# A change to a kernel

A Trainium2 kernel in Tile for eight cores. Each change is traced through the code before it is run; then its result is given, and at the end why.

## The inputs

From the reference program:

~~~python
D_MODEL = 1024
BATCH = 1
SEQ = 128
DEPTH = 2
DEC_BATCH = 1
DEC_SEQ = 256
PAST_LEN = 128
GRID_W = 64
HEAD_DIM = 64
D_ATT = D_MODEL // 2
D_CMLP = D_MODEL // 4
D_CONV = D_MODEL - D_ATT - D_CMLP
D_MIX = D_ATT + D_CMLP + D_CONV
H_ATT = D_ATT // HEAD_DIM
H_CMLP = D_CMLP // HEAD_DIM
CHUNK = 128
CONV_W = 3
NA_KH = 8
NA_KW = 16
NA_QB = 16
NA_KB = 32
D_IN = 3 * D_ATT + 2 * D_CMLP + 3 * D_CONV
D_FF = 2816
N_EXPERTS = 8
TOP_K = 2
N_MOD = 6
EPS = 1e-6
NEG_INF = -1e30
N_DENSE = (DEPTH + 1) // 2
N_MOE = DEPTH // 2
kernel_name = "hybrid_natten_gmlp_shortconv_dit_step"
_drawn_inputs = setup_float32
def setup_float32(seed: int = 0) -> dict:
    key = jax.random.key(0)
    ks = jax.random.split(key, 24)
    nrm = lambda k, shape, s: jax.random.normal(k, shape, jnp.float32) * s
    cache_shape = (DEC_BATCH, DEPTH, PAST_LEN, H_ATT, HEAD_DIM)
    return {
        'x_prompt': nrm(ks[0], (BATCH, SEQ, D_MODEL), 1.0),
        'x_sample': nrm(ks[1], (DEC_BATCH, DEC_SEQ, D_MODEL), 1.0),
        'cache_k': nrm(ks[2], cache_shape, 1.0),
        'cache_v': nrm(ks[3], cache_shape, 1.0),
        'c': nrm(ks[4], (DEC_BATCH, D_MODEL), 1.0),
        'c_ctx': nrm(ks[5], (D_MODEL,), 1.0),
        'w_ada': nrm(ks[6], (DEPTH, D_MODEL, N_MOD * D_MODEL), 0.5 * D_MODEL ** -0.5),
        'b_ada': nrm(ks[7], (DEPTH, N_MOD * D_MODEL), 0.01),
        'norm_g': 1.0 + nrm(ks[8], (DEPTH, 4, D_MODEL), 0.01),
        'w_in': nrm(ks[9], (DEPTH, D_MODEL, D_IN), D_MODEL ** -0.5),
        'w_out': nrm(ks[10], (DEPTH, D_MIX, D_MODEL), D_MIX ** -0.5),
        'rpb': nrm(ks[11], (DEPTH, H_ATT, 2 * NA_KH - 1, 2 * NA_KW - 1), 0.1),
        'g_v': 1.0 + nrm(ks[12], (DEPTH, D_CMLP), 0.01),
        'w_s': nrm(ks[13], (DEPTH, H_CMLP, CHUNK, CHUNK), CHUNK ** -0.5),
        'b_s': 1.0 + nrm(ks[14], (DEPTH, H_CMLP, CHUNK), 0.01),
        'w_conv': nrm(ks[15], (DEPTH, D_CONV, CONV_W), CONV_W ** -0.5),
        'w_ffn_gu': nrm(ks[16], (N_DENSE, D_MODEL, 2 * D_FF), D_MODEL ** -0.5),
        'w_ffn_d': nrm(ks[17], (N_DENSE, D_FF, D_MODEL), D_FF ** -0.5),
        'w_router': nrm(ks[18], (N_MOE, D_MODEL, N_EXPERTS), D_MODEL ** -0.5),
        'w_moe_gu': nrm(ks[19], (N_MOE, N_EXPERTS, D_MODEL, 2 * D_FF), D_MODEL ** -0.5),
        'w_moe_d': nrm(ks[20], (N_MOE, N_EXPERTS, D_FF, D_MODEL), D_FF ** -0.5),
    }
def setup_float32(seed=0):
    import zlib
    import numpy as np
    out = dict(_drawn_inputs(seed))
    spreads = {}
    factors = {'rpb': 200.0,
     'g_v': 141.561,
     'b_s': 200.0,
     'cache_k': 8.0,
     'cache_v': 5.527,
     'norm_g': 2.875}
    for name, (base, spread) in spreads.items():
        noise = np.random.default_rng([zlib.crc32(name.encode()), seed]).standard_normal(out[name].shape)
        drawn = base * np.exp(spread * noise) if base else spread * noise
        out[name] = __import__('jax').numpy.asarray(drawn.astype(out[name].dtype))
    for name, factor in factors.items():
        out[name] = (out[name] * factor).astype(out[name].dtype)
    return out
def setup_inputs():
    return {k: jnp.asarray(v).astype(jnp.bfloat16) for k, v in setup_float32(0).items()}
~~~

## The kernel

This version passes the check below. Parts that the changes do not touch are left out, as marked.

~~~python
import numpy as np
import ml_dtypes
import concourse.bass as bass
from concourse import mybir
BF = mybir.dt.bfloat16
F32 = mybir.dt.float32
I32 = mybir.dt.int32
ALU = mybir.AluOpType
AF = mybir.ActivationFunctionType
AX = mybir.AxisListType
GROUPS = [list(range(8))]
ALL = ("core_a", "core_b", "hbm")
PAIR = ("core_a", "core_b")
EPS = 1e-6
def input_shard_spec():
    return {
        "cache_k": (None, None, None, ALL, None),
        "cache_v": (None, None, None, ALL, None),
        "c": (None, ALL),
        "c_ctx": (ALL,),
        "w_ada": (None, ALL, None),
        "rpb": (None, ALL, None, None),
        "g_v": (None, ALL),
        "w_s": (None, PAIR, None, None),
        "b_s": (None, PAIR, None),
        "w_conv": (None, ALL, None),
        "w_ffn_d": (None, ALL, None),
        "w_moe_gu": (None, ALL, None, None),
        "w_moe_d": (None, ALL, None, None),
    }
def _window_mask():
    c = np.arange(64)
    start = np.clip(c - 8, 0, 48)
    valid = (c[None, :] >= start[:, None]) & (c[None, :] < start[:, None] + 16)
    m = np.where(valid, 0.0, -1e30).astype(np.float32)
    return np.tile(m, (2, 4)).astype(ml_dtypes.bfloat16)
def kernel(tc, ins, outs):
    nc = tc.nc
    V, S, G, T, SP = nc.vector, nc.scalar, nc.gpsimd, nc.tensor, nc.sync
    W = 384
    SYNC = mybir.DependencyInfo(mybir.DependencyClass.Sync, mybir.DependencyReason.DATA)
    ident_d = nc.inline_tensor(np.eye(128).astype(ml_dtypes.bfloat16))
    mask_d = nc.inline_tensor(_window_mask())
    tri_d = nc.inline_tensor(np.triu(np.ones((128, 128)), 1).astype(ml_dtypes.bfloat16))
    iota_d = nc.inline_tensor(np.tile(np.arange(1, W + 1), (128, 1)).astype(np.float16))
    scr = [nc.dram_tensor(f"toep{l}", [64, 7, 128], BF) for l in range(2)]
    pid = SP.partition_id()
    with (
        tc.manual_schedule(),
        tc.sbuf_pool(name="keep", bufs=1) as keep,
        tc.sbuf_pool(name="ring", bufs=18) as ring,
        tc.sbuf_pool(name="tmp", bufs=2) as tmp,
        tc.psum_pool(name="ps", bufs=8) as psum_main,
    ):
        psp = [psum_main]
        def ps(shape, dt=F32):
            n = int(np.prod(shape[1:]))
            full = psp[0].tile([128, 512 if dt == F32 else 1024], dt, name="ps", tag="ps")
            v = full[: shape[0], :n]
            if len(shape) == 3:
                v = v.rearrange("p (a b) -> p a b", a=shape[1])
            elif len(shape) == 4:
                v = v.rearrange("p (a b c) -> p a b c", a=shape[1], b=shape[2])
            return v
        def kt(shape, dt, name, tag=None):
            return keep.tile(shape, dt, name=name, tag=tag or name)
        hall = kt([128, 8, 8, 48], BF, "hall")
        rows = kt([128, 3, 1024], BF, "rows")
        grecv = kt([128, 3, 2], BF, "grecv")
        frecv = kt([128, 8, 384], BF, "frecv")
# ... lines 71 to 81 left out
        ones = wide[:, 0:128]
# ... lines 83 to 92 left out
        def table(func):
            S.activation(dmy[:, 1:2], dmy[:, 0:1], func)
        craw = kt([128, 2], BF, "craw")
        S.dma_start(out=craw[:, 0:1], in_=ins["c_ctx"][:].rearrange("(p o) -> p o", o=1))
        table(AF.Silu)
        wada = {}
        def load_ada(l, j):
            t = ring.tile([128, 2048], BF, name="w", tag="w")
            d = SP.dma_start(out=t[:], in_=ins["w_ada"][l, :, j * 2048:(j + 1) * 2048])
            wada[l, j] = t
            return d
        load_ada(0, 0)
        SP.dma_start(out=craw[:, 1:2], in_=ins["c"][0, :].rearrange("(p o) -> p o", o=1))
        csil = kt([128, 2], F32, "csil")
        S.activation(csil[:], craw[:], AF.Silu)
        ident = kt([128, 128], BF, "ident")
        stg1 = kt([96, 128], BF, "stg1", tag="stg1")
        xr = kt([128, 3, 1024], BF, "xr", tag="b0")
        SP.dma_start(out=xr[:, 0, :], in_=ins["x_prompt"][0])
        for t in range(2):
            SP.dma_start(out=xr[:, 1 + t, :], in_=ins["x_sample"][0, 128 * t:128 * t + 128, :])
        stg2 = kt([64, 128], BF, "stg2")
        SP.dma_start(out=ident[:], in_=ident_d[:, :])
        SP.dma_start(out=stg1[:], in_=ins["b_ada"][:, :].rearrange("l (n p) -> (l n) p", p=128))
        SP.dma_start(out=stg2[:], in_=ins["norm_g"][:, :, :].rearrange("l f (n p) -> (l f n) p", p=128))
        for l in range(2):
            SP.dma_start(out=pad[:, l, :, 48:79],
                         in_=ins["rpb"][l, 0:1, 4:11, :].broadcast_to([64, 7, 31]))
        def after(dma, send):
            tc.add_manual_dep(dma.ins, send, SYNC, reason="keep the DMA engines free for the exchange")
        def load_win(l, dep, mid=lambda: None):
            t = tmp.tile([128, 8, 352], BF, name="win", tag="win", bufs=1)
            w = ins["w_in"]
            offs = [(1024, 64, 256), (1792, 32, 320), (0, 64, 0), (512, 64, 64), (1536, 32, 128), (2048, 32, 160),
                    (2304, 32, 192), (2560, 32, 224)]
            for i, (src, n, dst) in enumerate(offs):
                d = SP.dma_start(out=t[:, :, dst:dst + n],
                                 in_=w[l, :, bass.ds(pid * n + src, n)].rearrange("(k p) c -> p k c", p=128))
                if i == 0 and dep:
                    after(d, dep)
                if i == 3:
                    mid()
            return t
        def load_wout(l, dep=None):
            ts = []
            w = ins["w_out"]
            for j in range(4):
                t = ring.tile([128, 2, 1024], BF, name="w", tag="w")
                d = SP.dma_start(out=t[0:64], in_=w[l, 128 * j:128 * j + 128, :].rearrange("(r p) n -> p r n", p=64))
                if j == 0 and dep:
                    after(d, dep)
                SP.dma_start(out=t[64:96], in_=w[l, 512 + 64 * j:512 + 64 * j + 64, :].rearrange("(r p) n -> p r n", p=32))
                SP.dma_start(out=t[96:128], in_=w[l, 768 + 64 * j:768 + 64 * j + 64, :].rearrange("(r p) n -> p r n", p=32))
                ts.append(t)
            return ts
        moe_w = []
        def load_moe(n, dep=None):
            for i in range(n):
                j = len(moe_w)
                if j < 22:
                    c = (j // 2) * 256 + (j % 2) * 2816
                    t = ring.tile([128, 8, 256], BF, name="w", tag="w")
                    d = SP.dma_start(out=t[:], in_=ins["w_moe_gu"][0, 0, :, c:c + 256].rearrange("(k p) c -> p k c", p=128))
                else:
                    t = ring.tile([128, 2, 1024], BF, name="w", tag="w")
                    d = SP.dma_start(out=t[:], in_=ins["w_moe_d"][0, 0, (j - 22) * 256:(j - 21) * 256, :].rearrange("(k p) n -> p k n", p=128))
                if i == 0 and dep:
                    after(d, dep)
                moe_w.append(t)
        wsr = kt([128, 2, 128], BF, "wsr")
        ckr = kt([128, 2, 64], BF, "ckr")
        cv2 = kt([128, 2, 64], BF, "cv2")
        cv = [cv2[:, l, :] for l in range(2)]
# ... lines 166 to 172 left out
        toep = [[toep2[:, l, t, :] for t in range(2)] for l in range(2)]
        tri = kt([128, 128], BF, "tri")
        iot = kt([128, W], mybir.dt.float16, "iot")
        wrr = kt([128, 8, 8], BF, "wrr")
        xo = kt([48, 1024], BF, "xo", tag="rsend")
        def load_toep(l):
            for h in range(2):
                for t in range(2):
                    src = bass.AP(scr[l], (3 - 2 * t - h) * 128 + 63, [[7 * 128 - 1, 64], [128, 4], [1, 64]])
                    SP.dma_start(out=toep2[h * 64:h * 64 + 64, l, t, :].rearrange("p (a b) -> p a b", a=4), in_=src)
        def load_params_a():
            for l in range(2):
                SP.dma_start(out=scr[l][:, :, :], in_=pad[:, l])
            SP.dma_start(out=ckr[:], in_=ins["cache_k"][0, :, :, 0, :].rearrange("l t d -> t l d"))
            SP.dma_start(out=mask[:], in_=mask_d[:, :])
        def load_params_b():
            load_toep(0)
            load_ada(0, 1)
            SP.dma_start(out=wcv[:], in_=ins["w_conv"][:, :, :].rearrange("l c j -> c l j"))
            SP.dma_start(out=wsr[:], in_=ins["w_s"][:, 0].rearrange("l p q -> p l q"))
            SP.dma_start(out=gvb2[:], in_=ins["g_v"][:, :].unsqueeze(0).broadcast_to([128, 2, 32]))
            load_ada(0, 2)
            SP.dma_start(out=cv2[:], in_=ins["cache_v"][0, :, :, 0, :].rearrange("l t d -> t l d"))
            for l in range(2):
                SP.dma_start(out=bsr2[:, l, :].rearrange("p (c q) -> p c q", c=3), in_=ins["b_s"][l, 0:1, :].unsqueeze(1).broadcast_to([1, 3, 128]))
            SP.dma_start(out=xo[0:16, :], in_=ins["x_prompt"][0, bass.ds(pid * 16, 16), :])
            SP.dma_start(out=xo[16:48, :], in_=ins["x_sample"][0, bass.ds(pid * 32, 32), :])
        def load_moe_params():
            SP.dma_start(out=tri[:], in_=tri_d[:, :])
            SP.dma_start(out=iot[:], in_=iota_d[:, :])
            SP.dma_start(out=wrr[:], in_=ins["w_router"][0].rearrange("(k p) e -> p k e", p=128))
        def warm(n):
            p = ps([128, 512])
            for _ in range(n):
                T.matmul(p, lhsT=ones, rhs=wide[:], start=True, stop=True)
        with tc.collective(replica_groups=GROUPS, shared_outs=[b[:] for b in shared], sems=24) as cc:
            semi = iter(range(24))
            def send(dst, src, pat, kind="repeat"):
                sem = cc.sems[next(semi)]
                inc = cc.remote_dma_broadcast_einops(dst, src, remote_sem=sem, **{kind: pat})
                cc.wait_inc(sem, inc, acquire=[dst])
                return cc.last_trigger.ins.name
# ... lines 215 to 219 left out
            def ada_part(l, j, msend, off):
                p = ps([128, 16, 4])
                w = wada[l, j]
                for n in range(16):
                    T.matmul(p[:, n, :], lhsT=w[:, n * 128:(n + 1) * 128], rhs=chl[:], start=True, stop=True)
                V.tensor_reduce(msend[:, off:off + 32].rearrange("p (n s) -> p n s", s=2),
                                p.rearrange("p n (h s) -> p n s h", h=2), AX.X, ALU.add)
            def ada_sum(l, i0, i1, recv):
                n = (i1 - i0) * 16
                mv = mod[l][:, i0:i1].rearrange("p i d s -> p (i d s)")
                V.tensor_reduce(mv, recv[:].rearrange("p r f -> p f r"), AX.X, ALU.add)
                bv = bT[:, l * 48 + i0 * 8:l * 48 + i1 * 8]
                V.tensor_tensor(mod[l][:, i0:i1].rearrange("p i d s -> p (i d) s"),
                                mod[l][:, i0:i1].rearrange("p i d s -> p (i d) s"),
                                bv.unsqueeze(2).broadcast_to([128, n // 2, 2]), ALU.add)
# ... lines 235 to 257 left out
            def rsqrt_mean(out, in_, scale, n):
                t = tmp.tile([128, 3], F32, name="rsm", tag="rsm")
                V.tensor_scalar(t[:in_.shape[0], :n], in_, scale, EPS, ALU.mult, ALU.add)
                G.tensor_tensor(out, t[:in_.shape[0], :n], mhalf[:in_.shape[0], :n], ALU.pow)
# ... lines 262 to 267 left out
            def gb(l, f):
                return gT[:, l, f, :].unsqueeze(2).broadcast_to([128, 8, 2])
# ... lines 270 to 275 left out
            def pxk(k):
                return pxn[k // 2][:, k % 2, :] if k < 6 else pxn[k - 3][:, 0, :]
# ... lines 278 to 295 left out
            def trans_k(l):
                p = ps([64, 128], BF)
                T.transpose(p, ckr[:, l, :], ident[:])
                V.tensor_copy(kcT[l][:], p)
            def trans_w(l):
                p = ps([128, 128], BF)
                T.transpose(p, wsr[:, l, :], ident[:])
                V.tensor_copy(wsT[l][:], p)
            def conv_diag(l):
                for j in range(3):
                    V.tensor_scalar(dw[l][:, j, :], ident[0:32, 0:32], wcf[:, l, j:j + 1], None, ALU.mult)
            def mix_params(l):
                V.scalar_tensor_tensor(Af[l][:], mod[l][:, 4], 1.0, gb(l, 2), ALU.add, ALU.mult)
                V.tensor_tensor(Gm[l][:], mod[l][:, 2], gb(l, 1), ALU.mult)
                V.tensor_tensor(Gf[l][:], mod[l][:, 5], gb(l, 3), ALU.mult)
            def split(fn):
                for s, a, b in ((0, 0, 16), (1, 16, 48)):
                    fn(s, slice(a, b))
            def mulvec(out, in_, vec):
                split(lambda s, c: V.tensor_tensor(out[:, :, c], in_[:, :, c], vec[:, :, s:s + 1].broadcast_to([128, 8, c.stop - c.start]), ALU.mult))
            def sum_sq(src):
                sq = tmp.tile([128, 8, 48], BF, name="sq", tag="sq", bufs=1)
                S.activation(sq[:], src, AF.Square)
                pc = ps([48, 1])
                for k in range(8):
                    T.matmul(pc, lhsT=sq[:, k, :], rhs=onem[:], start=k == 0, stop=k == 7)
                return pc
            def spread(pc):
                r = tmp.tile([48, 1], F32, name="rr", tag="rr")
                rsqrt_mean(r[:], pc, 1.0, 1)
                dg = tmp.tile([48, 48], F32, name="dgr", tag="dgr")
                V.tensor_scalar(dg[:], identf, r[:], None, ALU.mult)
                pr = ps([128, 48])
                T.matmul(pr, lhsT=ones_f[:], rhs=dg[:], start=True, stop=True)
                return pr.unsqueeze(1).broadcast_to([128, 8, 48])
            def residual(y, Gvec):
                pc = sum_sq(y)
                warm(3)
                yg = tmp.tile([128, 8, 48], F32, name="e0", tag="e0")
                mulvec(yg, y, Gvec)
                r = spread(pc)
                warm(4)
                V.tensor_tensor(yg[:], yg[:], r, ALU.mult)
                V.tensor_tensor(xT[:], xT[:], yg[:], ALU.add)
            def prenorm(Avec, shvec, out, nwarm=0):
                pc = sum_sq(xT[:])
                warm(3)
                xa = tmp.tile([128, 8, 48], F32, name="e0", tag="e0")
                mulvec(xa, xT, Avec)
                r = spread(pc)
                if nwarm:
                    warm(nwarm)
                V.tensor_tensor(xa[:], xa[:], r, ALU.mult)
                split(lambda s, c: V.tensor_tensor(out[:, :, c], xa[:, :, c], shvec[:, :, s:s + 1].broadcast_to([128, 8, c.stop - c.start]), ALU.add))
            def blk(ap, off, n):
                return ap[:, off:off + n].rearrange("p (r t) -> p r t", r=8)
            nat = ((0, 16, 0, 128, 1), (16, 48, 128, 256, 131))
            def mixer(l, h, win, wo, hooks):
# ... lines 354 to 368 left out
                vmT = tmp.tile([32, 384], F32, name="vmT", tag="vmT", bufs=1)
                V.tensor_copy(vmT[:], pV[64:96])
                vT = tmp.tile([64, 384], BF, name="vT", tag="vT", bufs=1)
# ... lines 372 to 379 left out
                gvm = tmp.tile([128, 3, 32], F32, name="gvm", tag="gvm")
                kT = tmp.tile([64, 384], BF, name="kT", tag="kT", bufs=1)
                qT = tmp.tile([64, 384], BF, name="qT", tag="qT", bufs=1)
# ... lines 383 to 385 left out
                sqv = tmp.tile([128, 3, 32], F32, name="sqv", tag="sqv")
# ... lines 387 to 393 left out
                uG = tmp.tile([32, 384], F32, name="uG", tag="uG", bufs=1)
                S.activation(uG[:], pB[0:32], AF.Gelu_apprx_tanh)
                table(AF.Exp)
                cgs = tmp.tile([32, 384], F32, name="cgs", tag="cgs", bufs=1)
# ... lines 398 to 401 left out
                vr = tmp.tile([128, 3, 64], BF, name="vr", tag="vr", bufs=1)
# ... lines 403 to 417 left out
                rv = tmp.tile([128, 3], F32, name="rv", tag="rv")
                gvg = tmp.tile([128, 3, 32], F32, name="gvg", tag="gvg")
                for i, (pS, nk, vals, off) in enumerate(jobs):
                    nm = tmp.tile([128, 1], F32, name="nm", tag=f"nm{i}")
                    V.tensor_reduce(nm[:], pS, AX.X, ALU.max, negate=True)
                    P.append(tmp.tile([128, nk * 128], BF, name="P", tag=f"P{i}", bufs=1))
                    sm.append(tmp.tile([128, 1], F32, name="sm", tag=f"sm{i}"))
                    S.activation(P[i][:], pS, AF.Exp, bias=nm[:], accum_out=sm[i][:])
                    if i == 0:
                        st = tmp.tile([128, 3], F32, name="st", tag="st")
# ... lines 428 to 430 left out
                vmf = tmp.tile([128, 3, 32], F32, name="vmf", tag="vmf")
                G.tensor_tensor(vmf[:], gvg[:], rv[:].unsqueeze(2).broadcast_to([128, 3, 32]), ALU.mult)
                vmh = tmp.tile([128, 3, 32], BF, name="vmh", tag="vmh")
                G.tensor_copy(vmh[:], vmf[:])
                vml = tmp.tile([128, 3, 32], BF, name="vml", tag="vml")
# ... lines 436 to 439 left out
                bgs = tmp.tile([32, 384], F32, name="bgs", tag="bgs", bufs=1)
                S.copy(bgs[:], pB[32:64])
                for i in range(3):
                    rs.append(tmp.tile([128, 1], F32, name="rs", tag=f"rs{i}"))
                    dg.append(tmp.tile([128, 128], BF, name="dg", tag=f"dg{i}", bufs=1))
# ... lines 445 to 452 left out
                for i, (pS, nk, vals, off) in enumerate(jobs):
# ... lines 454 to 456 left out
                    PT.append(tmp.tile([128, nk, 128], BF, name="PT", tag=f"PT{i}", bufs=1))
# ... lines 458 to 465 left out
                oT = tmp.tile([128, 8, 48], BF, name="oT", tag="oT", bufs=1)
# ... lines 467 to 491 left out
            def send_f(n):
                a, b = {3: (0, 4), 6: (4, 7), 7: (7, 8)}[n]
                return send(frecv[:].rearrange("p r (k t) -> p r k t", k=8)[:, :, a:b, :], fs[:, :, a:b, :], "R p S k t -> S p R k t", "rearrange")
            def reduce_f():
                pF = ps([128, 384])
                for a, b in ((0, 192), (192, 336), (336, 384)):
                    for r in range(8):
                        T.matmul(pF[:, a:b], lhsT=ident[:], rhs=frecv[:, r, a:b], start=r == 0, stop=r == 7)
                return pF.rearrange("p (k t) -> p k t", k=8)
            wts = {}
            def l0_ssr(e):
                wts["wo0"] = load_wout(0, e)
                wo0.extend(wts["wo0"])
            def l0_o(e):
# ... lines 506 to 509 left out
                for j in range(4):
                    t = ring.tile([128, 2, 704], BF, name="w", tag="w")
# ... lines 512 to 518 left out
                t = ring.tile([128, 2, 1024], BF, name="w", tag="w")
                (SP.dma_start(out=t[:], in_=ins["w_ffn_d"][0, 0:256, :].rearrange("(k p) n -> p k n", p=128)))
                wfd.append(t)
                t = ring.tile([128, 2, 1024], BF, name="w", tag="w")
# ... lines 523 to 551 left out
            aT = tmp.tile([128, 3, 384], BF, name="aTf", tag="aTf", bufs=1)
            for f in range(3):
                m = 128 if f < 2 else 96
                pg = ps([128, 8, 48])
                pu = ps([128, 8, 48])
                for k in range(8):
                    T.matmul(pg[:m], lhsT=wgu[k // 2][:, k % 2, f * 128:f * 128 + m], rhs=hall[:, :, k, :], start=k == 0, stop=k == 7)
                for k in range(8):
                    T.matmul(pu[:m], lhsT=wgu[k // 2][:, k % 2, 352 + f * 128:352 + f * 128 + m], rhs=hall[:, :, k, :], start=k == 0, stop=k == 7)
                g = tmp.tile([128, 384], F32, name="g", tag="g")
                S.activation(g[:m], pg[:m].rearrange("p a b -> p (a b)"), AF.Silu)
                V.tensor_tensor(aT[:m, f, :], g[:m], pu[:m].rearrange("p a b -> p (a b)"), ALU.mult)
            table(AF.Gelu_apprx_tanh)
            for j in range(3):
                ada_part(1, j, m2s, 32 * j)
            send(m2r[:], m2s[:], "R p f -> S p R f")
            for n in range(8):
                p = ps([128, 8, 48])
                for f in range(3):
                    m = 128 if f < 2 else 96
                    T.matmul(p, lhsT=wfd[f // 2][:m, f % 2, n * 128:(n + 1) * 128], rhs=aT[:m, f, :], start=f == 0, stop=f == 2)
                (V.tensor_copy if n % 2 else S.copy)(fs[:, :, n, :], p)
                if n in (3, 6, 7):
                    e = send_f(n)
            wo1.extend(load_wout(1, e))
            ada_sum(1, 0, 6, m2r)
            V.scalar_tensor_tensor(Am[1][:], mod[1][:, 1], 1.0, gb(1, 0), ALU.add, ALU.mult)
            mix_params(1)
            warm(9)
# ... lines 581 to 587 left out
            def l1_ssr(e):
                load_moe(5, e)
            def l1_o(e):
                load_moe(7, e)
                V.tensor_copy(wrf[:], wrr[:])
                for s_, a, b in ((0, 0, 16), (1, 16, 48)):
                    G.tensor_copy(shb[:, :, a:b], mod[1][:, 3, :, s_:s_ + 1].broadcast_to([128, 8, b - a]))
                p = ps([48, 8])
                for k in range(8):
                    T.matmul(p, lhsT=shb[:, k, :], rhs=wrf[:, k, :], start=k == 0, stop=k == 7)
                V.tensor_copy(ctab[:], p)
            mixer(1, lambda k, s: hall[:, :, k, 16:48] if s else hall[:, :, k, 0:16], win1, wo1, {"ssr": l1_ssr, "o": l1_o})
            pus = [ps([128, 512]) for i in range(3)]
            gts = [kt([128, W], F32, f"gt{i}") for i in range(3)]
            for i in range(3):
                G.memset(gts[i][:], 0.0)
                S.copy(pus[i][:, 0:W], gts[i][:])
            xa = tmp.tile([128, 8, 48], F32, name="e0", tag="e0")
            pc = sum_sq(xT[:])
            mulvec(xa, xT, Af[1])
            pL = ps([48, 8])
            for k in range(8):
                T.matmul(pL, lhsT=xa[:, k, :], rhs=wrf[:, k, :], start=k == 0, stop=k == 7)
            warm(1)
            r = tmp.tile([48, 1], F32, name="rr", tag="rr")
            rsqrt_mean(r[:], pc, 1.0, 1)
            dg = tmp.tile([48, 48], F32, name="dgr", tag="dgr")
            V.tensor_scalar(dg[:], identf, r[:], None, ALU.mult)
            pr = ps([128, 48])
            T.matmul(pr, lhsT=ones_f[:], rhs=dg[:], start=True, stop=True)
            warm(2)
            lg = tmp.tile([48, 8], F32, name="lg", tag="lg")
            V.scalar_tensor_tensor(lg[:], pL, r[:], ctab[:], ALU.mult, ALU.add)
            top = tmp.tile([48, 8], F32, name="top", tag="top")
            V.max(top[:], lg[:])
            V.tensor_tensor(xa[:], xa[:], pr.unsqueeze(1).broadcast_to([128, 8, 48]), ALU.mult)
            nm1 = tmp.tile([48, 1], F32, name="nm1", tag="nm1")
            V.tensor_scalar(nm1[:], top[:, 0:1], -1.0, None, ALU.mult)
            hb = kt([128, 8, 48], BF, "hb")
            V.tensor_tensor(hb[:], xa[:], shb[:], ALU.add)
            ex = tmp.tile([48, 8], F32, name="ex", tag="ex")
            S.activation(ex[:], lg[:], AF.Exp, bias=nm1[:])
            rsend = kt([48, 1024], BF, "rsend", tag="rsend")
            gsend = kt([48, 8, 2], BF, "gsend")
            p = ps([48, 1024], BF)
            for k in range(8):
                T.transpose(p[:, k * 128:(k + 1) * 128], hb[:, k, :], ident[:])
            sel = tmp.tile([48, 8], F32, name="sel", tag="sel")
            den = tmp.tile([48, 1], F32, name="den", tag="den")
            V.scalar_tensor_tensor(sel[:], lg[:], top[:, 1:2], ex[:], ALU.is_ge, ALU.mult, accum_out=den[:])
            V.reciprocal(den[:], den[:])
            V.tensor_scalar(gsend[:, :, 0], sel[:], den[:], None, ALU.mult)
            V.scalar_tensor_tensor(gsend[:, :, 1], sel[:], den[:], gsend[:, :, 0], ALU.mult, ALU.subtract)
            S.copy(rsend[:, 0:448], p[:, 0:448])
            V.tensor_copy(rsend[:, 448:1024], p[:, 448:1024])
            table(AF.Silu)
            warm(8)
            sem = cc.sems[next(semi)]
            inc = 0
            for b in range(3):
                inc += cc.remote_dma_broadcast_einops(grecv[:, b, :], gsend[16 * b:16 * b + 16], remote_sem=sem, rearrange="R p S f -> S (R p) f")
            cc.wait_inc(sem, inc, acquire=[grecv[:]])
            def send_rows(src):
                for b in range(3):
                    sem = cc.sems[next(semi)]
                    inc = cc.remote_dma_broadcast_einops(rows[:, b, :], src[16 * b:16 * b + 16, :], remote_sem=sem, repeat="R p f -> S (R p) f")
                    cc.wait_inc(sem, inc, acquire=[rows[:, b, :]])
            sem = cc.sems[next(semi)]
            inc = 0
            for b in range(3):
                inc += cc.remote_dma_broadcast_einops(rows[:, b, :], rsend[16 * b:16 * b + 16, :], remote_sem=sem, repeat="R p f -> S (R p) f")
            cc.wait_inc(sem, inc, acquire=[rows[:]])
            load_moe(33 - len(moe_w), cc.last_trigger.ins.name)
            for l in range(2):
                SP.dma_start(out=outs[2][0, l].rearrange("t h d -> t h d"), in_=kvr[l][:, :, 0:64])
                SP.dma_start(out=outs[3][0, l].rearrange("t h d -> t h d"), in_=kvr[l][:, :, 64:128])
            m01 = kt([128, 3], BF, "m01")
            V.tensor_scalar(m01[:], grecv[:, :, 0], 0.0, None, ALU.is_gt)
            pP = ps([128, 4])
            for b in range(3):
                T.matmul(pP[0:1, 3:4], lhsT=ones[:, 0:1], rhs=m01[:, b:b + 1], start=b == 0, stop=b == 2)
            for b in range(3):
                for c in range(b):
                    T.matmul(pP[:, b:b + 1], lhsT=ones, rhs=m01[:, c:c + 1], start=c == 0, stop=False)
                T.matmul(pP[:, b:b + 1], lhsT=tri[:], rhs=m01[:, b:b + 1], start=b == 0, stop=True)
            cnt = kt([1, 1], I32, "cnt")
            V.tensor_scalar(cnt[:], pP[0:1, 3:4], 1.0, None, ALU.max)
            q1 = kt([128, 3], F32, "q1")
            V.scalar_tensor_tensor(q1[:], pP[:, 0:3], 1.0, m01[:], ALU.add, ALU.mult)
            oneh = kt([128, 3, W], BF, "oneh", tag="b1")
            for r in range(3):
                V.tensor_scalar(oneh[:, r, :], iot[:], q1[:, r:r + 1], None, ALU.is_equal)
            wid = kt([1, 2], I32, "wid")
            for c in range(2):
                V.tensor_scalar(wid[:, c:c + 1], pP[0:1, 3:4], 128.0 * (c + 1), 383.0, ALU.is_gt, ALU.mult)
            V.tensor_scalar(wid[:], wid[:], 1.0, None, ALU.add)
            for eng in (T, S, V):
                n = eng.value_load(cnt[0:1, 0:1], min_val=1, max_val=W)
                eng.move_shape([eng.shape_register(0)], [[(1, n), (0, 1), (0, 1), (0, 1)]])
            def dy(eng, ap, reg=0):
                return ap.shape_from_register(eng.shape_register(reg))
            def copy_dy(i, out, in_):
                if i % 2:
                    V.tensor_copy(dy(V, out), dy(V, in_))
                else:
                    S.activation(dy(S, out), dy(S, in_), AF.Copy)
            he = kt([128, 8, W], BF, "he", tag="b0")
            for k in range(8):
                p = ps([128, W])
                for r in range(3):
                    T.matmul(dy(T, p), lhsT=rows[:, r, k * 128:(k + 1) * 128], rhs=dy(T, oneh[:, r, :]), start=r == 0, stop=r == 2)
                copy_dy(k, he[:, k, :], p)
            gsl = kt([128, 3], F32, "gsl")
            ohT = kt([128, 3, 384], BF, "ohT")
            def slot_maps():
                pg = ps([128, 3])
                for c in range(3):
                    for r in range(3):
                        for x in range(2):
                            T.matmul(pg[:, c:c + 1], lhsT=oneh[:, r, c * 128:(c + 1) * 128], rhs=grecv[:, r, x:x + 1],
                                     start=r == 0 and x == 0, stop=r == 2 and x == 1)
                V.tensor_copy(gsl[:], pg)
                for c in range(3):
                    p = ps([128, 384], BF)
                    for r in range(3):
                        T.transpose(p[:, r * 128:(r + 1) * 128], oneh[:, r, c * 128:(c + 1) * 128], ident[:])
                    V.tensor_copy(ohT[:, c, :], p)
            am = kt([128, 22, W], BF, "am")
            xtok = kt([48, 1024], F32, "xtok")
            for f in range(22):
                wg, wu, h2 = moe_w[f // 2 * 2], moe_w[f // 2 * 2 + 1], f % 2
                pg = ps([128, W])
                pu = pus[f % 3][:, 0:W]
                g = gts[f % 3]
                for k in range(8):
                    T.matmul(dy(T, pg), lhsT=wg[:, k, h2 * 128:(h2 + 1) * 128], rhs=dy(T, he[:, k, :]), start=k == 0, stop=k == 7)
                for k in range(8):
                    T.matmul(dy(T, pu), lhsT=wu[:, k, h2 * 128:(h2 + 1) * 128], rhs=dy(T, he[:, k, :]), start=k == 0, stop=k == 7)
                S.activation(dy(S, g[:]), dy(S, pg), AF.Silu)
                V.tensor_tensor(am[:, f, :], g[:], pu, ALU.mult)
                if f == 3:
                    slot_maps()
                if f == 5:
                    for h in range(2):
                        p = ps([48, 512])
                        for k in range(4):
                            T.matmul(p[:, k * 128:(k + 1) * 128], lhsT=xT[:, 4 * h + k, :], rhs=identF[:], start=True, stop=True)
                        V.tensor_copy(xtok[:, h * 512:h * 512 + 512], p)
                if f == 20:
                    for c in range(2):
                        n = T.value_load(wid[0:1, c:c + 1], min_val=1, max_val=W)
                        T.move_shape([T.shape_register(1 + c)], [[(1, n), (0, 1), (0, 1), (0, 1)]])
            wmd = moe_w[22:]
            fT = kt([128, 8, W], BF, "fT", tag="b1")
            fr = kt([128, 3, 1024], BF, "fr", tag="b2")
            def down(n):
                p = ps([128, W])
                for f in range(22):
                    T.matmul(dy(T, p), lhsT=wmd[f // 2][:, f % 2, n * 128:(n + 1) * 128], rhs=dy(T, am[:, f, :]), start=f == 0, stop=f == 21)
                S.activation(dy(S, fT[:, n, :]), dy(S, p), AF.Copy)
            def to_slots(n):
                p = ps([128, 3, 128], BF)
                for c in range(3):
                    T.transpose(p[:, c, :], fT[:, n, c * 128:(c + 1) * 128], ident[:])
                V.tensor_tensor(fr[:, :, n * 128:(n + 1) * 128], p, gsl[:].unsqueeze(2).broadcast_to([128, 3, 128]), ALU.mult)
            def to_tokens(n):
                p = ps([128, 384])
                T.matmul(p, lhsT=fr[:, 0, n * 128:(n + 1) * 128], rhs=ohT[:, 0, :], start=True, stop=False)
                for c in (1, 2):
                    T.matmul(dy(T, p, c), lhsT=fr[:, c, n * 128:(n + 1) * 128], rhs=dy(T, ohT[:, c, :], c), start=False, stop=c == 2)
                S.activation(fs[:, :, n, :].rearrange("p s (b t) -> p s b t", b=3), p.rearrange("p (b s t) -> p s b t", b=3, s=8), AF.Copy)
                if n in (3, 6, 7):
                    send_f(n)
            for n in range(8):
                down(n)
                if n:
                    to_slots(n - 1)
                if n > 1:
# ... lines 766 to 774 left out
            for k in range(8):
                T.transpose(p[:, k * 128:(k + 1) * 128], yb[:, k, :], ident[:])
            r = tmp.tile([48, 1], F32, name="rr", tag="rr")
            rsqrt_mean(r[:], pc, 1.0, 1)
            osend = kt([48, 1024], BF, "osend", tag="rsend")
            V.scalar_tensor_tensor(osend[:], p, r[:], xtok[:], ALU.mult, ALU.add)
            send_rows(osend)
            SP.dma_start(out=outs[0][0], in_=rows[:, 0, :])
            for b in range(2):
                (S if b else SP).dma_start(out=outs[1][0].rearrange("(r b t) d -> b r t d", r=8, b=2)[b], in_=rows[:, b + 1, :])
~~~

## The check

Each version is built for the chip and then run in the instruction-level simulator with its race detector on. The run must end, and the outputs must be finite and agree with the reference within bounds. A version can fail by a data race, a semaphore race, a deadlock, NaN or inf, wrong values, a read of memory that it has not written, or a refusal by the build. The simulator fills memory that was never written with NaN and refuses most reads of bytes that still belong to an earlier tile. Tile gives a tile its slot at its first write; tiles of one tag take their slots in the order in which the code first writes them, while other ready work may be reordered; a deadlock over slots is found when the kernel is built.

## Change 1, to the kernel above

~~~diff
--- before.py
+++ after.py
@@ -25,8 +25,7 @@
         "b_s": (None, PAIR, None),
         "w_conv": (None, ALL, None),
         "w_ffn_d": (None, ALL, None),
-        "w_moe_gu": (None, ALL, None, None),
-        "w_moe_d": (None, ALL, None, None),
+        "w_moe_d": (None, None, "core_a", None),
     }
 def _window_mask():
     c = np.arange(64)
@@ -146,19 +145,46 @@
                 ts.append(t)
             return ts
         moe_w = []
+        ex_id = (pid % 4, 7 - pid % 4)
+        fcol = (pid // 4) * 1408
         def load_moe(n, dep=None):
+            gu, wd = ins["w_moe_gu"], ins["w_moe_d"]
             for i in range(n):
                 j = len(moe_w)
                 if j < 22:
-                    c = (j // 2) * 256 + (j % 2) * 2816
+                    e, i2 = j // 11, j % 11
+                    x = bass.ds(ex_id[e], 1)
                     t = ring.tile([128, 8, 256], BF, name="w", tag="w")
-                    d = SP.dma_start(out=t[:], in_=ins["w_moe_gu"][0, 0, :, c:c + 256].rearrange("(k p) c -> p k c", p=128))
+                    if i2 < 10:
+                        parts = [(0, (i2 // 2) * 256 + (i2 % 2) * 2816, 256)]
+                    else:
+                        parts = [(0, 1280, 128), (128, 1280 + 2816, 128)]
+                    for o, c, m in parts:
+                        d = SP.dma_start(out=t[:, :, o:o + m],
+                                         in_=gu[0, x, :, bass.ds(fcol + c, m)].rearrange("e (k p) c -> p (e k) c", p=128))
+                        if i == 0 and dep and o == 0:
+                            after(d, dep)
                 else:
                     t = ring.tile([128, 2, 1024], BF, name="w", tag="w")
-                    d = SP.dma_start(out=t[:], in_=ins["w_moe_d"][0, 0, (j - 22) * 256:(j - 21) * 256, :].rearrange("(k p) n -> p k n", p=128))
-                if i == 0 and dep:
-                    after(d, dep)
+                    j -= 22
+                    if j < 10:
+                        e, r = j // 5, (j % 5) * 256
+                        parts = [(slice(0, 2), e, r, 256)]
+                    else:
+                        parts = [(slice(e, e + 1), e, 1280, 128) for e in range(2)]
+                    for k, e, r, m in parts:
+                        d = SP.dma_start(out=t[:, k, :], in_=wd[0, bass.ds(ex_id[e], 1), r:r + m, :].rearrange("e (k p) n -> p (e k) n", p=128))
+                        if i == 0 and dep:
+                            after(d, dep)
                 moe_w.append(t)
+        def w_up(e, f):
+            if f == 10:
+                t = moe_w[e * 11 + 10]
+                return t[:, :, 0:128], t[:, :, 128:256]
+            b, h = e * 11 + f // 2 * 2, (f % 2) * 128
+            return moe_w[b][:, :, h:h + 128], moe_w[b + 1][:, :, h:h + 128]
+        def w_down(e, f):
+            return moe_w[32][:, e, :] if f == 10 else moe_w[22 + e * 5 + f // 2][:, f % 2, :]
         wsr = kt([128, 2, 128], BF, "wsr")
         ckr = kt([128, 2, 64], BF, "ckr")
         cv2 = kt([128, 2, 64], BF, "cv2")
@@ -589,7 +615,9 @@
                 load_moe(5, e)
             def l1_o(e):
                 load_moe(7, e)
-                V.tensor_copy(wrf[:], wrr[:])
+                V.tensor_copy(wrf[:, :, 0:4], wrr[:, :, 0:4])
+                for j in range(4):
+                    V.tensor_copy(wrf[:, :, 4 + j:5 + j], wrr[:, :, 7 - j:8 - j])
                 for s_, a, b in ((0, 0, 16), (1, 16, 48)):
                     G.tensor_copy(shb[:, :, a:b], mod[1][:, 3, :, s_:s_ + 1].broadcast_to([128, 8, b - a]))
                 p = ps([48, 8])
@@ -636,8 +664,8 @@
             den = tmp.tile([48, 1], F32, name="den", tag="den")
             V.scalar_tensor_tensor(sel[:], lg[:], top[:, 1:2], ex[:], ALU.is_ge, ALU.mult, accum_out=den[:])
             V.reciprocal(den[:], den[:])
-            V.tensor_scalar(gsend[:, :, 0], sel[:], den[:], None, ALU.mult)
-            V.scalar_tensor_tensor(gsend[:, :, 1], sel[:], den[:], gsend[:, :, 0], ALU.mult, ALU.subtract)
+            for a in range(2):
+                V.tensor_scalar(gsend[:, 4 * a:4 * a + 4, :], sel[:].rearrange("p (e i) -> p i e", e=2), den[:], None, ALU.mult)
             S.copy(rsend[:, 0:448], p[:, 0:448])
             V.tensor_copy(rsend[:, 448:1024], p[:, 448:1024])
             table(AF.Silu)
@@ -661,105 +689,129 @@
             for l in range(2):
                 SP.dma_start(out=outs[2][0, l].rearrange("t h d -> t h d"), in_=kvr[l][:, :, 0:64])
                 SP.dma_start(out=outs[3][0, l].rearrange("t h d -> t h d"), in_=kvr[l][:, :, 64:128])
-            m01 = kt([128, 3], BF, "m01")
-            V.tensor_scalar(m01[:], grecv[:, :, 0], 0.0, None, ALU.is_gt)
-            pP = ps([128, 4])
+            m01 = kt([128, 3, 2], BF, "m01")
+            V.tensor_scalar(m01[:], grecv[:], 0.0, None, ALU.is_gt)
+            pP = ps([128, 4, 2])
             for b in range(3):
-                T.matmul(pP[0:1, 3:4], lhsT=ones[:, 0:1], rhs=m01[:, b:b + 1], start=b == 0, stop=b == 2)
+                T.matmul(pP[0:1, 3, :], lhsT=ones[:, 0:1], rhs=m01[:, b, :], start=b == 0, stop=b == 2)
             for b in range(3):
                 for c in range(b):
-                    T.matmul(pP[:, b:b + 1], lhsT=ones, rhs=m01[:, c:c + 1], start=c == 0, stop=False)
-                T.matmul(pP[:, b:b + 1], lhsT=tri[:], rhs=m01[:, b:b + 1], start=b == 0, stop=True)
-            cnt = kt([1, 1], I32, "cnt")
-            V.tensor_scalar(cnt[:], pP[0:1, 3:4], 1.0, None, ALU.max)
-            q1 = kt([128, 3], F32, "q1")
-            V.scalar_tensor_tensor(q1[:], pP[:, 0:3], 1.0, m01[:], ALU.add, ALU.mult)
-            oneh = kt([128, 3, W], BF, "oneh", tag="b1")
-            for r in range(3):
-                V.tensor_scalar(oneh[:, r, :], iot[:], q1[:, r:r + 1], None, ALU.is_equal)
-            wid = kt([1, 2], I32, "wid")
+                    T.matmul(pP[:, b, :], lhsT=ones, rhs=m01[:, c, :], start=c == 0, stop=False)
+                T.matmul(pP[:, b, :], lhsT=tri[:], rhs=m01[:, b, :], start=b == 0, stop=True)
+            cnt = kt([1, 2], I32, "cnt")
+            V.tensor_scalar(cnt[:], pP[0:1, 3, :], 1.0, None, ALU.max)
+            q1 = kt([128, 3, 2], F32, "q1")
+            V.scalar_tensor_tensor(q1[:], pP[:, 0:3, :], 1.0, m01[:], ALU.add, ALU.mult)
+            oneh = kt([128, 2, 3, W], BF, "oneh", tag="b1")
+            for e in range(2):
+                for r in range(3):
+                    V.tensor_scalar(oneh[:, e, r, :], iot[:], q1[:, r, e:e + 1], None, ALU.is_equal)
+                if e == 0:
+                    for eng in (T, S, V):
+                        for x in range(2):
+                            n = eng.value_load(cnt[0:1, x:x + 1], min_val=1, max_val=W)
+                            eng.move_shape([eng.shape_register(x)], [[(1, n), (0, 1), (0, 1), (0, 1)]])
+            def dy(eng, ap, reg):
+                return ap.shape_from_register(eng.shape_register(reg))
+            def copy_dy(i, out, in_, reg):
+                if i % 2:
+                    V.tensor_copy(dy(V, out, reg), dy(V, in_, reg))
+                else:
+                    S.activation(dy(S, out, reg), dy(S, in_, reg), AF.Copy)
+            he = [kt([128, 8, W], BF, f"he{e}", tag=("b0", "b2")[e]) for e in range(2)]
+            for e in range(2):
+                for k in range(8):
+                    p = ps([128, W])
+                    for r in range(3):
+                        T.matmul(dy(T, p, e), lhsT=rows[:, r, k * 128:(k + 1) * 128], rhs=dy(T, oneh[:, e, r, :], e), start=r == 0, stop=r == 2)
+                    copy_dy(k, he[e][:, k, :], p, e)
+            cf = kt([1, 4], F32, "cf")
+            wid = kt([1, 8], I32, "wid")
+            V.tensor_copy(cf[:, 0:2], pP[0:1, 3, :])
+            V.tensor_reduce(cf[:, 2:3], cf[:, 0:2], AX.X, ALU.max)
             for c in range(2):
-                V.tensor_scalar(wid[:, c:c + 1], pP[0:1, 3:4], 128.0 * (c + 1), 383.0, ALU.is_gt, ALU.mult)
+                V.tensor_scalar(wid[:, 2 * c:2 * c + 2], cf[:, 0:2], 128.0 * (c + 1), 383.0, ALU.is_gt, ALU.mult)
+                for i, m in enumerate((127.0, 255.0)):
+                    V.tensor_scalar(wid[:, 4 + 2 * i + c:5 + 2 * i + c], cf[:, 2:3], 128.0 * (c + 1), m, ALU.is_gt, ALU.mult)
             V.tensor_scalar(wid[:], wid[:], 1.0, None, ALU.add)
-            for eng in (T, S, V):
-                n = eng.value_load(cnt[0:1, 0:1], min_val=1, max_val=W)
-                eng.move_shape([eng.shape_register(0)], [[(1, n), (0, 1), (0, 1), (0, 1)]])
-            def dy(eng, ap, reg=0):
-                return ap.shape_from_register(eng.shape_register(reg))
-            def copy_dy(i, out, in_):
-                if i % 2:
-                    V.tensor_copy(dy(V, out), dy(V, in_))
-                else:
-                    S.activation(dy(S, out), dy(S, in_), AF.Copy)
-            he = kt([128, 8, W], BF, "he", tag="b0")
-            for k in range(8):
-                p = ps([128, W])
+            ohT = tmp.tile([128, 2, 3, 384], BF, name="ohT", tag="win", bufs=1)
+            gf = kt([128, 3, 2], F32, "gf")
+            def slot_map(e):
+                V.tensor_copy(gf[:, :, e], grecv[:, :, e])
                 for r in range(3):
-                    T.matmul(dy(T, p), lhsT=rows[:, r, k * 128:(k + 1) * 128], rhs=dy(T, oneh[:, r, :]), start=r == 0, stop=r == 2)
-                copy_dy(k, he[:, k, :], p)
-            gsl = kt([128, 3], F32, "gsl")
-            ohT = kt([128, 3, 384], BF, "ohT")
-            def slot_maps():
-                pg = ps([128, 3])
-                for c in range(3):
-                    for r in range(3):
-                        for x in range(2):
-                            T.matmul(pg[:, c:c + 1], lhsT=oneh[:, r, c * 128:(c + 1) * 128], rhs=grecv[:, r, x:x + 1],
-                                     start=r == 0 and x == 0, stop=r == 2 and x == 1)
-                V.tensor_copy(gsl[:], pg)
+                    V.tensor_scalar(oneh[:, e, r, :], oneh[:, e, r, :], gf[:, r, e:e + 1], None, ALU.mult)
                 for c in range(3):
                     p = ps([128, 384], BF)
                     for r in range(3):
-                        T.transpose(p[:, r * 128:(r + 1) * 128], oneh[:, r, c * 128:(c + 1) * 128], ident[:])
-                    V.tensor_copy(ohT[:, c, :], p)
+                        T.transpose(p[:, r * 128:(r + 1) * 128], oneh[:, e, r, c * 128:(c + 1) * 128], ident[:])
+                    V.tensor_copy(ohT[:, e, c, :], p)
             am = kt([128, 22, W], BF, "am")
             xtok = kt([48, 1024], F32, "xtok")
-            for f in range(22):
-                wg, wu, h2 = moe_w[f // 2 * 2], moe_w[f // 2 * 2 + 1], f % 2
-                pg = ps([128, W])
-                pu = pus[f % 3][:, 0:W]
-                g = gts[f % 3]
-                for k in range(8):
-                    T.matmul(dy(T, pg), lhsT=wg[:, k, h2 * 128:(h2 + 1) * 128], rhs=dy(T, he[:, k, :]), start=k == 0, stop=k == 7)
-                for k in range(8):
-                    T.matmul(dy(T, pu), lhsT=wu[:, k, h2 * 128:(h2 + 1) * 128], rhs=dy(T, he[:, k, :]), start=k == 0, stop=k == 7)
-                S.activation(dy(S, g[:]), dy(S, pg), AF.Silu)
-                V.tensor_tensor(am[:, f, :], g[:], pu, ALU.mult)
-                if f == 3:
-                    slot_maps()
-                if f == 5:
-                    for h in range(2):
-                        p = ps([48, 512])
-                        for k in range(4):
-                            T.matmul(p[:, k * 128:(k + 1) * 128], lhsT=xT[:, 4 * h + k, :], rhs=identF[:], start=True, stop=True)
-                        V.tensor_copy(xtok[:, h * 512:h * 512 + 512], p)
-                if f == 20:
-                    for c in range(2):
-                        n = T.value_load(wid[0:1, c:c + 1], min_val=1, max_val=W)
-                        T.move_shape([T.shape_register(1 + c)], [[(1, n), (0, 1), (0, 1), (0, 1)]])
-            wmd = moe_w[22:]
-            fT = kt([128, 8, W], BF, "fT", tag="b1")
-            fr = kt([128, 3, 1024], BF, "fr", tag="b2")
-            def down(n):
+            for e in range(2):
+                for f in range(11):
+                    wg, wu = w_up(e, f)
+                    i = e * 11 + f
+                    pg = ps([128, W])
+                    pu = pus[i % 3][:, 0:W]
+                    g = gts[i % 3]
+                    for k in range(8):
+                        T.matmul(dy(T, pg, e), lhsT=wg[:, k, :], rhs=dy(T, he[e][:, k, :], e), start=k == 0, stop=k == 7)
+                    for k in range(8):
+                        T.matmul(dy(T, pu, e), lhsT=wu[:, k, :], rhs=dy(T, he[e][:, k, :], e), start=k == 0, stop=k == 7)
+                    S.activation(dy(S, g[:], e), dy(S, pg, e), AF.Silu)
+                    V.tensor_tensor(am[:, i, :], g[:], pu, ALU.mult)
+                    if i in (3, 6):
+                        slot_map(i // 6)
+                    if i == 9:
+                        for h in range(2):
+                            p = ps([48, 512])
+                            for k in range(4):
+                                T.matmul(p[:, k * 128:(k + 1) * 128], lhsT=xT[:, 4 * h + k, :], rhs=identF[:], start=True, stop=True)
+                            V.tensor_copy(xtok[:, h * 512:h * 512 + 512], p)
+                    if i == 17:
+                        for c in range(6):
+                            n = T.value_load(wid[0:1, c:c + 1], min_val=1, max_val=W)
+                            T.move_shape([T.shape_register(2 + c)], [[(1, n), (0, 1), (0, 1), (0, 1)]])
+                        for c in range(2):
+                            n = S.value_load(wid[0:1, 6 + c:7 + c], min_val=1, max_val=W)
+                            S.move_shape([S.shape_register(8 + c)], [[(1, n), (0, 1), (0, 1), (0, 1)]])
+            fT = [kt([128, 8, W], BF, "fT0", tag="b0"), tmp.tile([128, 3, W], BF, name="fT1", tag="aTf", bufs=1)]
+            fr = kt([128, 3, 6, 128], BF, "fr", tag="b2")
+            G.memset(fT[0][:], 0.0)
+            G.memset(fT[1][:], 0.0)
+            G.memset(fr[:], 0.0)
+            def down(e, n):
                 p = ps([128, W])
-                for f in range(22):
-                    T.matmul(dy(T, p), lhsT=wmd[f // 2][:, f % 2, n * 128:(n + 1) * 128], rhs=dy(T, am[:, f, :]), start=f == 0, stop=f == 21)
-                S.activation(dy(S, fT[:, n, :]), dy(S, p), AF.Copy)
+                for f in range(11):
+                    T.matmul(dy(T, p, e), lhsT=w_down(e, f)[:, n * 128:(n + 1) * 128], rhs=dy(T, am[:, e * 11 + f, :], e), start=f == 0, stop=f == 10)
+                copy_dy(0 if e else n, fT[e][:, n % 3 if e else n, :], p, e)
             def to_slots(n):
-                p = ps([128, 3, 128], BF)
-                for c in range(3):
-                    T.transpose(p[:, c, :], fT[:, n, c * 128:(c + 1) * 128], ident[:])
-                V.tensor_tensor(fr[:, :, n * 128:(n + 1) * 128], p, gsl[:].unsqueeze(2).broadcast_to([128, 3, 128]), ALU.mult)
+                src = (fT[0][:, n, :], fT[1][:, n % 3, :])
+                pa = ps([128, 2, 128])
+                pb = ps([128, 4, 128])
+                for e in range(2):
+                    T.matmul(pa[:, e, :], lhsT=src[e][:, 0:128], rhs=ident[:], start=True, stop=True)
+                for c in (1, 2):
+                    for e in range(2):
+                        T.matmul(dy(T, pb[:, 2 * c - 2 + e, :], 5 + c), lhsT=src[e][:, c * 128:c * 128 + 128], rhs=dy(T, ident[:], 5 + c), start=True, stop=True)
+                V.tensor_copy(fr[:, n % 3, 0:2, :], pa)
+                for c in (1, 2):
+                    S.activation(dy(S, fr[:, n % 3, 2 * c:2 * c + 2, :].rearrange("p a b -> p (a b)"), 7 + c),
+                                 dy(S, pb[:, 2 * c - 2:2 * c, :].rearrange("p a b -> p (a b)"), 7 + c), AF.Copy)
             def to_tokens(n):
                 p = ps([128, 384])
-                T.matmul(p, lhsT=fr[:, 0, n * 128:(n + 1) * 128], rhs=ohT[:, 0, :], start=True, stop=False)
+                for e in range(2):
+                    T.matmul(p, lhsT=fr[:, n % 3, e, :], rhs=ohT[:, e, 0, :], start=e == 0, stop=False)
                 for c in (1, 2):
-                    T.matmul(dy(T, p, c), lhsT=fr[:, c, n * 128:(n + 1) * 128], rhs=dy(T, ohT[:, c, :], c), start=False, stop=c == 2)
+                    for e in range(2):
+                        T.matmul(dy(T, p, 2 * c + e), lhsT=fr[:, n % 3, 2 * c + e, :], rhs=dy(T, ohT[:, e, c, :], 2 * c + e), start=False, stop=c == 2 and e == 1)
                 S.activation(fs[:, :, n, :].rearrange("p s (b t) -> p s b t", b=3), p.rearrange("p (b s t) -> p s b t", b=3, s=8), AF.Copy)
                 if n in (3, 6, 7):
                     send_f(n)
             for n in range(8):
-                down(n)
+                down(0, n)
+            for n in range(8):
+                down(1, n)
                 if n:
                     to_slots(n - 1)
                 if n > 1:
~~~

### Trace

1. Hunks in order.
   - `input_shard_spec`: `w_moe_gu` becomes unsharded; `w_moe_d` is cut on F by `core_a`.
   - `load_moe`: still 33 ring tiles, now for two experts and half of F, at offsets computed from `pid`; `w_up` and `w_down` index them.
   - `wrf`: expert columns 4..7 are reversed.
   - `gsend`: the last axis becomes the two experts, not hi/lo.
   - Routing: `m01`, `pP`, `cnt`, `q1`, `oneh` (tag b1) and `he` (tags b0, b2) gain an expert axis. `wid` grows to 8 and `cf` is new.
   - `ohT` moves to tmp tag `win`; `gf` replaces `gsl`, and the gate is multiplied into `oneh`.
   - Tail: `fT` is at b0 and tmp `aTf`, `fr` at b2 is a ring of 3. Shape registers are 0..7 on T, 0, 1, 8, 9 on S, 0, 1 on V.

2. Weight slices. `PAIR` cuts four heads of `w_s`, and `load_win` gives core pid channels `pid*32` of 256. Head = pid//2, so `core_a` is the top bit if it has size 2, and `fcol = (pid // 4) * 1408` agrees with the half of `w_moe_d` that the core holds. Last rows: 1280+128 = 1408, the exact local extent. Last gu column: 1408+1280+2816+128 = 5632 = 2*D_FF. In bounds.

3. Do tile indices match the readers? For e=1, f=0: b=11, gate from tile 11 (i2=0, column 0), up from tile 12 (i2=1, column 2816). f=9: b=11+8=19, h=128, tiles 19 and 20, columns 1024+128. f=10: tile 21, halves filled by two DMAs. Down: e=1, f=9 is tile 22+5+4=31, k=1; f=10 is tile 32, where `slice(e, e+1)` fills both k. Every byte read is written.

4. Ring slots: 18. Tile 32 needs the slot freed by about tile 14, whose last reader is e=1, f=3. All gu tiles are read before any `w_down`, and the 11 down tiles fit together. For their ring slots, the loads on SP wait for matmuls that need earlier tiles. No cycle.

5. Do gates reach the right core? `sel` position q holds expert q for q<4, and 4+j holds 7-j. `"p (e i) -> p i e"` puts sel[4e+i] at gsend[4a+i, e]. Core 6: i=2, gates of experts 2 and 5; `ex_id` = (2, 5). Cores 2 and 6 share the pair with different F halves, so the eight-core sum is complete. `ctab` and `pL` both use the permuted `wrf`, and the max is order-free.

6. Losing the low part of the gate: it is rounded once to BF, about 2^-9 relative. `oneh` holds 0 or 1, so scaling in place adds no rounding. Output passes through BF anyway. No large error follows.

7. `pP` groups share one bank. Column group 3 opens and closes first; then b=0, b=1, b=2 each open and close in turn. The Trainium skill (PSUM page) states that `first_mm` clears bits and not data, so finished columns keep their sums. The ranks come out per expert.

8. `pP` now lives through 16 `ps` tiles, since `cf` reads it after the `he` loop. Banks: three `pus`, one `pP`, four left for `p`. Each `p` is freed by `copy_dy`, which needs nothing from `cf`. With slots drawn from a free pool this cannot block.

9. Register widths. `wid[2c+e]` is 384 or 1 on count_e > 128(c+1), loaded to T registers 2..5; `to_tokens` uses 2*c+e with c=1,2, giving 2..5. `wid[4], wid[5]` are 128 or 1 in T registers 6, 7; `5 + c` gives 6, 7. `wid[6], wid[7]` are 256 or 1 in S registers 8, 9; `7 + c` gives 8, 9. All match. The number of shape registers is not stated by the Trainium skill.

10. Does S read unwritten `pb`? If max count > 128, T writes 128 columns for both experts, and S reads 256 flat columns, all written. Otherwise T writes column 0 of each, and S reads one, column 0 of block 0. Covered. Same for c=2 with blocks 2 and 3.

11. Unwritten `fr` or `fT`? `G.memset` covers `fT[0]`, `fT[1]` and `fr` completely before `down`. Both operate in SBUF, legal for GpSimd. With count_e = 40 the columns from 40 on stay 0 in every reuse of `n % 3`, as the copy width is fixed. If the width is 1 in `to_tokens`, the added term is `ohT` column 0 of a slot block beyond the count: `oneh` there is 0, and `fr` is finite. It adds 0.

12. `V.tensor_tensor(am[:, i, :], g[:], pu, ALU.mult)` is full width. `gts` were memset and `pus` were filled by `S.copy`. After e=0 with 100 tokens, e=1 with 60 leaves stale finite values in 60..99, but `down(1, n)` reads `am` through register 1 only. Closed. With a zero count, `cnt` is 1 and `he` column 0 is a product with zeros.

13. In-place scaling of `oneh`: `slot_map(0)` at i=3 and `slot_map(1)` at i=6 (6//6=1) come after all `he` matmuls in the code, so Tile orders the write after those reads. Its only later readers are the transposes, which want the gated map. `gf[:, r, e:e+1]` is written first, on V; Tile adds the same-engine wait that the Trainium skill (VectorE page) says is needed.

14. Tag lifetimes. b0: `he[0]` ends at i=10, `fT[0]` is first written after i=21. b2: `he[1]` ends at i=21, then `fr`. b1: `oneh` is 2*3*384*2 = 4608 B, below the 6144 of the former `fT`. `win`: 4608 against 5632. `aTf`: same shape. No growth of note.
   `he[1]` takes b2 earlier than the former `fr`. Earlier users of b2 are in lines left out. Printed late readers such as `kvr` sit behind `load_moe` on SP, and their tags are not printed; no deadlock is shown.

15. `to_slots` matmul: lhsT [128 d, 128 slots], rhs `ident`, output [slot, d], F32, `pb` 512 columns = one bank. `fr` ring: `to_slots(n-1)` and `to_tokens(n-2)` use slots (n-1)%3 and (n-2)%3, distinct. `fT[1]` at n%3 is not overwritten before `to_slots` reads it.

16. Weighing: no fault appears on the printed lines. The riskiest new access is the register-wide copy from `pb`, closed by `wid` columns 4..7 sharing one threshold per c. Residual doubt lies in b2's earlier holder and the shape-register count. The forecast is that the run ends with values in bounds.

Verdict before the run: it passes the check (chance of passing: 77 in 100).

### Result

The version passed the check.

## Why change 1 passed

A near version read memory that it had not written, or went out of bounds:

~~~text
concourse.bass_interp.WorkerFailure: Worker process crashed during simulation: 1 (exit code 1), 2 (exit code 1), 3 (exit code 1), 4 (exit code 1), 5 (exit code 1), 6 (exit code 1), 7 (exit code 1), 8 (exit code 1)
Worker 1 raised RuntimeError: Attempt to read data for sbuf tensor fT0_2367 (id: 268) accessed memory that's potentially conflicting with
- xr_150 (line 65, id: 30)
(The other workers' errors are in this exception's `raised`, and on stderr.)
~~~

From that version to this one:

~~~diff
--- before.py
+++ after.py
@@ -778,4 +778,7 @@
             fT = [kt([128, 8, W], BF, "fT0", tag="b0"), tmp.tile([128, 3, W], BF, name="fT1", tag="aTf", bufs=1)]
             fr = kt([128, 3, 6, 128], BF, "fr", tag="b2")
+            G.memset(fT[0][:], 0.0)
+            G.memset(fT[1][:], 0.0)
+            G.memset(fr[:], 0.0)
             def down(e, n):
                 p = ps([128, W])
~~~

The risky place is `fT[0]`, which takes tag `b0`, where `xr` and later `he[0]` lived. `down(0, n)` writes it through `copy_dy`, only as many columns per row as register 0 holds. `to_slots` then reads fixed ranges: `src[e][:, 0:128]` on every call, and `src[e][:, c * 128:c * 128 + 128]` for c = 1, 2. Any column past the expert's token count still holds bytes of an earlier tile.

`G.memset(fT[0][:], 0.0)` makes all 8 × 384 columns belong to `fT0` before the first `down`. The near version differs only in lacking the three memsets, and its message names exactly this: a read of `fT0` meeting bytes of `xr`. That `xr` is named and not `he0` is likely because the columns past the count were not written under `he0` either, as `copy_dy` fills `he` by the same register.

The deciding rule is the checker's: most reads of bytes that still belong to an earlier tile are refused, and the matmul reads of `fT[0]` in `to_slots` are among them. The values matter too. As lhsT columns, stale data would land in `fr` rows past the count; there `ohT` is 0, so finite leftovers would cancel and only NaN or inf bits would spoil the sum. The memsets of `fT[1]` and `fr` guard similar partial writes; what their absence alone gives is not run.

On a chip. No chip run of this version is shown, and a pass in the simulator leaves that open.

The trace in hindsight. The forecast was right. Step 11 decided it, naming the memsets of `fT[0]`, `fT[1]` and `fr` before `down`. Step 16 ranks `pb` as riskiest instead, though step 10's count for it is correct.

Step 8 is true: the diff writes `V.tensor_copy(cf[:, 0:2], pP[0:1, 3, :])` after the 16 `ps` tiles of the `he` loop, and `copy_dy` frees each `p` in the four remaining banks. 

Steps 4 and 8 rest partly on how the build hands out slots; step 14 on unseen holders of b2. The pass settles these for the build, and shows register indices up to 9 are accepted by the tools.

To carry over. When tiles are written through a shape register and later read at fixed width in a reused tag, check that a full-width write under the new name comes before the first partial one.
